# A change to a kernel

A Trainium2 kernel in Tile. Each change is traced through the code before it is run; then its result is given, and at the end why.

## The inputs

From the reference program:

~~~python
D_MODEL = 1024
BATCH = 1
SEQ = 256
DEPTH = 4
N_MIXERS = 3
N_META = 16
NORM_EPS = 1e-6
FOX_HEADS = 16
FOX_HEAD_DIM = D_MODEL // FOX_HEADS
FOX_Q_BLOCK = 128
FOX_IN = 4 * D_MODEL + FOX_HEADS
GLA_HEADS = 4
GLA_DK = D_MODEL // 2 // GLA_HEADS
GLA_DV = D_MODEL // GLA_HEADS
GLA_GATE_RANK = 16
GLA_GATE_NORMALIZER = 16.0
GLA_CHUNK = 64
GLA_QK = GLA_HEADS * GLA_DK
GLA_V = GLA_HEADS * GLA_DV
GLA_IN = 2 * GLA_QK + 2 * GLA_V + GLA_GATE_RANK
GDN_HEADS = 8
GDN_DK = 128
GDN_DV = 128
GDN_CONV = 4
GDN_CHUNK = 64
GDN_CONV_DIM = 2 * GDN_HEADS * GDN_DK + GDN_HEADS * GDN_DV
GDN_IN = GDN_CONV_DIM + GDN_HEADS * GDN_DV + 2 * GDN_HEADS
D_FF = ((-(-8 * D_MODEL // 3) + 255) // 256) * 256
N_FOX = (DEPTH + 2) // 3
N_GLA = (DEPTH + 1) // 3
N_GDN = DEPTH // 3
kernel_name = "fox_gla_gdn_interleaved_hybrid"
_drawn_inputs = setup_inputs
def setup_inputs(seed: int = 0) -> dict:
    key = jax.random.key(seed)
    ks = jax.random.split(key, 24)
    def nrm(k, shape, fan_in):
        return jax.random.normal(k, shape, jnp.float32) * (fan_in ** -0.5)
    def gain(k, shape):
        return 1.0 + 0.02 * jax.random.normal(k, shape, jnp.float32)
    dt = jnp.exp(jax.random.uniform(ks[20], (N_GDN, GDN_HEADS), jnp.float32, np.log(1e-3), np.log(1e-1)))
    return {
        "x": jax.random.normal(ks[0], (BATCH, SEQ, D_MODEL), jnp.float32),
        "meta_tokens": jax.random.normal(ks[1], (N_META, D_MODEL), jnp.float32),
        "norm_mix": gain(ks[2], (DEPTH, D_MODEL)),
        "norm_ffn": gain(ks[3], (DEPTH, D_MODEL)),
        "w_gate_up": nrm(ks[4], (DEPTH, D_MODEL, 2 * D_FF), D_MODEL),
        "w_down": nrm(ks[5], (DEPTH, D_FF, D_MODEL), D_FF),
        "fox_w_in": nrm(ks[6], (N_FOX, D_MODEL, FOX_IN), D_MODEL),
        "fox_b_f": 2.0 + 0.5 * jax.random.normal(ks[7], (N_FOX, FOX_HEADS), jnp.float32),
        "fox_q_gain": gain(ks[8], (N_FOX, FOX_HEAD_DIM)),
        "fox_k_gain": gain(ks[9], (N_FOX, FOX_HEAD_DIM)),
        "fox_w_out": nrm(ks[10], (N_FOX, D_MODEL, D_MODEL), D_MODEL),
        "gla_w_in": nrm(ks[11], (N_GLA, D_MODEL, GLA_IN), D_MODEL),
        "gla_w_alpha2": nrm(ks[12], (N_GLA, GLA_GATE_RANK, GLA_QK), GLA_GATE_RANK),
        "gla_b_alpha": 0.1 * jax.random.normal(ks[13], (N_GLA, GLA_QK), jnp.float32),
        "gla_o_gain": gain(ks[14], (N_GLA, GLA_DV)),
        "gla_w_out": nrm(ks[15], (N_GLA, GLA_V, D_MODEL), GLA_V),
        "gdn_w_in": nrm(ks[16], (N_GDN, D_MODEL, GDN_IN), D_MODEL),
        "gdn_conv_w": nrm(ks[17], (N_GDN, GDN_CONV, 1, GDN_CONV_DIM), GDN_CONV),
        "gdn_a_log": jnp.log(jax.random.uniform(ks[18], (N_GDN, GDN_HEADS), jnp.float32, 1.0, 16.0)),
        "gdn_dt_bias": dt + jnp.log(-jnp.expm1(-dt)),
        "gdn_o_gain": gain(ks[19], (N_GDN, GDN_DV)),
        "gdn_w_out": nrm(ks[21], (N_GDN, GDN_HEADS * GDN_DV, D_MODEL), GDN_HEADS * GDN_DV),
    }
def setup_inputs(seed=0):
    import zlib
    import numpy as np
    out = dict(_drawn_inputs(seed))
    spreads = {}
    factors = {'fox_q_gain': 7.305, 'fox_k_gain': 7.242, 'gla_o_gain': 4.715, 'gdn_o_gain': 7.16}
    for name, (base, spread) in spreads.items():
        noise = np.random.default_rng([zlib.crc32(name.encode()), seed]).standard_normal(out[name].shape)
        drawn = base * np.exp(spread * noise) if base else spread * noise
        out[name] = __import__('jax').numpy.asarray(drawn.astype(out[name].dtype))
    for name, factor in factors.items():
        out[name] = (out[name] * factor).astype(out[name].dtype)
    return out
~~~

## The kernel

This version passes the check below. Parts that the changes do not touch are left out, as marked.

~~~python
from contextlib import ExitStack
import numpy as np
import concourse.bass as bass
import concourse.tile as tile
from concourse import mybir
F32 = mybir.dt.float32
F32R = mybir.dt.float32r
I32 = mybir.dt.int32
AF = mybir.ActivationFunctionType
ALU = mybir.AluOpType
AX = mybir.AxisListType
PSUM = bass.MemoryType.PSUM
DM = 1024
NM = 16
T = 272
TP = 288
DFF = 2816
KD = DM // 128
KF = DFF // 128
EPS = 1e-6
TILES = ((0, 96), (96, 96), (192, 80))
BIG = 1e30
FOX_GROUP = 2
GLA_GROUP = 8
GLA_GATES = 6
GDN_KEYS = 5
GDN_FREE = 19
GDN_XC = 6
GDN_DECAYS = 4
GDN_ORDER = (
# ... lines 31 to 38 left out
OUT_WIDE = 6
KEPT = ("_const_", "_z_", "_wraw_", "_wsp_", "_ps_")
def _layers():
    return (("fox", 0), ("gla", 0), ("gdn", 0), ("fox", 1))
# ... lines 43 to 45 left out
    def cols(c0):
        blocks.append([(0, c0, 128)])
# ... lines 48 to 66 left out
def out_order(kind):
    if kind != "gdn":
        return [(i, k) for i in range(KD) for k in range(KD)]
    return [
        (i, k)
        for i0, i1 in ((0, OUT_WIDE), (OUT_WIDE, KD))
        for k0 in (0, KD // 2)
        for i in range(i0, i1)
        for k in range(k0, k0 + KD // 2)
    ]
# ... lines 77 to 93 left out
    def __init__(self):
        self.parts, self.at, self.n = [], {}, 0
    def add(self, name, a):
        a = np.asarray(a, np.float32)
        full = np.zeros((128, a.shape[1]), np.float32)
        full[: a.shape[0]] = a
        self.at[name] = (self.n, a.shape[1])
        self.n += a.shape[1]
        self.parts.append(full)
    def array(self):
        return np.ascontiguousarray(np.concatenate(self.parts, axis=1))
def col_tiles(v):
    return np.ascontiguousarray(np.asarray(v).reshape(-1, 128).T)
# ... lines 107 to 122 left out
def level_mask(n, m):
    s, t = np.arange(n)[:, None], np.arange(n)[None, :]
    return ((s // (2 * m) == t // (2 * m)) & (s % (2 * m) < m) & (t % (2 * m) >= m)).astype(np.float32)
def shape_consts():
    c = Cols()
    c.add("ident", np.eye(128))
    c.add("ones", np.full((128, 1), 1.0 / DM))
    strip = np.zeros((128, 270))
    strip[:64, 14] = 1.0 / 64
    strip[64:, 15] = 1.0 / 64
    strip[:, 142] = 1.0
    c.add("strip", strip)
    c.add("sel", np.tile(np.eye(32, 16), (4, 1)))
    return c
def fox_mask():
    out = np.zeros((96, 96 + 192 + 272), np.float32)
    at = 0
    for q0, n in TILES:
        w = q0 + n
        t, s = q0 + np.arange(n)[:, None], np.arange(w)[None, :]
        out[:n, at : at + w] = np.where(s > t, BIG, 0.0)
        at += w
    out2 = out.copy()
    out2[:80, :96] = out[16:96, :96]
    out2[80:, :96] = 0.0
    return np.concatenate([out, out2], axis=1)
def gla_masks():
    d = [np.eye(96)]
    for m in (1, 2, 4, 8, 16):
        f = level_mask(96, m).reshape(96, 96 // (2 * m), 2, m)[:, :, 1, :]
        d.append(f.reshape(96, 48))
    return np.concatenate(d, axis=1).astype(np.float32)
def gdn_masks():
    s = np.arange(96)[:, None]
    tri = np.where(s <= np.arange(96)[None, :], 0.0, -BIG)
    return np.concatenate([tri, -level_mask(96, 16).T], axis=1).astype(np.float32)
def resets():
    d = np.ones((128, 4, TP), np.float32)
    for t0, _ in TILES:
        d[:, :, t0] = 0.0
    return d.reshape(128, 4 * TP)
class Ev:
    def __init__(self):
        self.t = None
class Late:
    def __init__(self, at, ins, unit, aps):
        self.at, self.ins, self.unit = at, ins, unit
        self.after, self.marks = {ins.name}, {a.name for a in aps}
class Lane:
    def __init__(self, trunk, eng, fixed, per):
        self.trunk, self.eng, self.fixed, self.per = trunk, eng, fixed, per
        self.busy, self.table = [], ()
        self.order, self.wide, self.late, self.split, self.floor = [], False, [], 0.0, 0.0
    TABLES = {AF.Exp: (AF.Exp, AF.Tanh), AF.Ln: (AF.Ln,), AF.Tanh: (AF.Exp, AF.Tanh), AF.Silu: (AF.Silu, AF.Tanh)}
# ... lines 177 to 211 left out
        before = max([x for x in self.order if x[0] < at], default=None)
# ... lines 213 to 225 left out
        at = 0
        t = ready
        for at, (a, b) in enumerate(self.busy):
# ... lines 229 to 238 left out
    def __init__(self, at, z, evs, lo, done, most):
        self.at, self.nk, self.z, self.evs, self.lo, self.done, self.most = at, len(at), z, evs, lo, done, most
        self.left = list(range(self.nk))
        self.p = None
class Trunk:
    NBANK = 8
    OPEN = 3
    AHEAD = 2
    WBUFS = 3
    RAWS = 3
    LAT = 0.14
    TICK = 3.413
# ... lines 251 to 256 left out
        self.written, self.last, self.held = {}, {}, {}
# ... lines 258 to 266 left out
    def rank(self, t):
        self.tc.cur_priority = 1000 + int(t * 1000)
    def area(self, ap):
        row = ap.ap[0][0]
        lo = ap.offset % row
        p0 = ap.start_partition()
        return p0, p0 + ap.shape[0], lo, lo + 1 + sum((n - 1) * s for s, n in ap.ap[1:] if s > 0)
    def done_at(self, ap):
        t = 0.0 if any(n in ap.tensor.tag for n in KEPT) else self.epoch
        at = self.written.get(ap.name)
        if at:
            p0, p1, lo, hi = self.area(ap)
            for (a, b, c, d), w in at:
                if w > t and a < p1 and p0 < b and c < hi and lo < d:
                    t = w
        return t
    def touch(self, ap, t, write):
        name = ap.name
        self.last[name] = max(t, self.last.get(name, 0.0))
        if write:
            p0, p1, lo, hi = new = self.area(ap)
            at = self.written.setdefault(name, [])
            at[:] = [(o, w) for o, w in at if not (p0 <= o[0] and o[1] <= p1 and lo <= o[2] and o[3] <= hi)]
            at.append((new, t))
    def behind(self, ins, prev):
        info = mybir.DependencyInfo(mybir.DependencyClass.NoSync, mybir.DependencyReason.SCHED_ONLY)
        self.tc.add_manual_dep(ins, prev, info, reason="order")
    def new_pools(self):
        self.late, self.epoch = [], self.now
    def follow(self, ins, aps, before):
        self.late = [w for w in self.late if w.unit not in self.begun]
        if self.s.wide:
            for w in self.late:
                w.after.add(ins.name)
                w.marks.update(a.name for a in aps)
        elif self.late:
            marks = [a.name if a.tensor.tag.startswith(("ps_", "w_", "wh_", "wl_")) else a.tensor.tag for a in aps]
            for w in self.late:
                if before in w.after or any(m in w.marks for m in marks):
                    w.after.add(ins.name)
                    w.marks.update(marks)
    def load(self, out, in_, free=0.0):
        self.issued = max(self.issued, free) + 0.48
        self.rank(self.issued)
        ins = self.nc.sync.dma_start(out, in_)
        self.follow(ins.ins, [out], None)
        self.loaded = max(self.loaded, self.issued + 0.65) + max(0.2, out.free_size() * out.shape[0] * 4 / 360e3)
        self.touch(out, self.loaded + 0.9, True)
    def pe(self, ins, cost, cols, aps, ready):
        if self.prev is not None:
# ... lines 317 to 325 left out
        self.now += cost if self.warm else 2 * cost
        self.touch(aps[0], self.now + 0.07, True)
    def mm(self, out, lhsT, rhs, start=True, stop=True, share=1.0):
        n = out.free_size()
        if lhsT.dtype == F32R:
            cost = max(0.1, n / 2400.0 + 0.003)
        else:
            n *= 4
            cost = max(0.07 + 0.0009 * lhsT.free_size(), n / 2400.0 + 0.003) * share
        ins = self.nc.tensor.matmul(out, lhsT, rhs, start=start, stop=stop)
        self.pe(ins, cost, n * rhs.shape[0] / 128, (out, lhsT, rhs), max(self.done_at(lhsT), self.done_at(rhs)) + self.LAT)
    def tr(self, out, in_):
        n = in_.shape[0]
        ins = self.nc.tensor.transpose(out, in_, self.con("ident")[:n, :n])
        self.pe(ins, 0.11, n, (out, in_), self.done_at(in_) + self.LAT)
    def go(self, gen):
        self.tasks.append([self.now, self.seq, gen, None])
        self.seq += 1
    def set(self, ev, *aps):
        ev.t = max([self.now] + [self.done_at(a) + self.LAT for a in aps])
    def bank(self):
        while not self.room(1):
            yield 0.1
        return self.take()
    def bankn(self, n):
        while not self.room(n):
            yield 0.1
        return [self.take() for _ in range(n)]
    def room(self, n):
        self.freed = [t for t in self.freed if t > self.now]
        return self.banks + len(self.freed) + n <= self.NBANK
    def take(self):
        self.banks += 1
        p = self.psum.tile([128, 512], F32, tag="ps", name="ps")
        self.taken = [p.name] + self.taken[: 2 * self.NBANK]
        for w in self.late:
            if any(o in w.marks for o in self.taken[self.NBANK :]):
                w.marks.add(p.name)
        return p
    def free(self, p):
        self.banks -= 1
        self.freed.append(self.last[p.name] + self.LAT)
    def hold(self, name, n):
        while self.held.get(name, 0) >= n:
            yield 0.1
        self.held[name] = self.held.get(name, 0) + 1
    def drop(self, name):
        self.held[name] -= 1
    def turn(self):
        soon = []
        if not self.warm and self.step(soon):
            return True
        for t in self.tasks:
            at, ev = t[0], t[3]
# ... lines 380 to 388 left out
            except StopIteration:
                self.tasks.remove(t)
                return True
            t[0], t[3] = self.now, None
            if isinstance(r, Ev):
# ... lines 394 to 396 left out
            else:
                for a in r if isinstance(r, tuple) else (r,):
                    t[0] = max(t[0], self.done_at(a) + self.LAT)
            return True
        if self.step(soon):
            return True
        soon += [t for t in self.freed if t > self.now]
        if not soon:
            return False
        self.now = max(self.now, min(soon)) + 1e-6
        return True
    def step(self, soon):
        while True:
            oldest = self.oldest()
            for d in self.open:
                for k in d.left:
# ... lines 413 to 421 left out
                    self.block(d, k, u)
                    return True
            if not self.bg:
                return False
# ... lines 426 to 437 left out
    def oldest(self):
        while self.used.get(self.first, 0) == 8:
            del self.used[self.first]
            self.first += 1
        return self.first
    def when(self, d, k):
        ev = d.evs[k]
        if ev is not None and ev.t is None:
            return None
        u = d.at[k] // 8
        return max(ev.t if ev is not None else 0.0, self.units[u][2] if u in self.units else 0.0)
# ... lines 449 to 452 left out
        wh, wl, _ = self.units[u]
# ... lines 454 to 469 left out
    def make_unit(self):
        w = self.wraw.tile([128, 1024], F32, tag="w", name="w")
        slot = self.nunit % self.RAWS
        self.load(w, self.io["w"][self.nunit], self.read[slot])
        wh = self.wsp.tile([128, 1024], F32R, tag="wh", name="wh")
        wl = self.wsp.tile([128, 1024], F32R, tag="wl", name="wl")
        self.touch(wh, self.ended[self.nunit % self.WBUFS], True)
        self.s.wide = self.v.wide = True
        self.s.activation(wh, w, AF.Copy)
        self.v.tensor_sub(wl, w, wh)
# ... lines 480 to 482 left out
        self.nunit += 1
    def dense(self, z, evs, nk, done, lo=0, wait=True):
        at = range(self.nblock, self.nblock + nk)
        self.bg.append(Dense(at, z, evs, lo, self.after(self.rs_ev, done) if wait else done, self.OPEN))
        self.nblock += nk
    def after(self, ev, done):
        def f(p):
            yield ev
            yield from done(p)
        return f
    def drain(self, cond=None):
        while not (cond and cond()):
            if not self.turn():
                break
        if cond is None:
            assert not self.tasks and not self.bg and not self.open, (len(self.tasks), len(self.bg), self.banks, self.freed)
        else:
            assert cond(), (len(self.tasks), len(self.bg), self.banks, self.freed, self.now)
    def par(self, name, i=0, rows=128, n=1, base=0):
        at, _ = self.pcols.at[name]
        return self.par_t[base : base + rows, at + i : at + i + n]
    def con(self, name):
        at, n = self.ccols.at[name]
        return self.con_t[:, at : at + n]
    def rsqrt(self, pool, out, m, scale=1.0, rest=False):
        shp = [m.shape[0], m.shape[1]]
        v = self.v
        def t(n):
            return pool.tile(shp, F32, tag="rq" + n, name="rq" + n, bufs=1)
        yield from self.hold("rq", 1)
        y0, a, b = t("0"), t("1"), t("2")
        v.tensor_scalar(y0.bitcast(I32), m.bitcast(I32), -0.5, float(0x5F1FFFF9), ALU.mult, ALU.add)
        c = 0.703952253
        v.tensor_mul(a, y0, y0)
        v.tensor_mul(a, a, m)
        if rest:
            yield a
        v.scalar_tensor_tensor(y0, a, 2.38924456, y0, ALU.subtract, ALU.mult)
        v.tensor_mul(a, y0, y0)
        v.scalar_tensor_tensor(a, a, c * c, m, ALU.mult, ALU.mult)
        if rest:
            yield a
        v.scalar_tensor_tensor(b, a, 10.0 / 3.0, a, ALU.subtract, ALU.mult)
        v.tensor_scalar(b, b, 5.0, -0.375 * c * scale, ALU.add, ALU.mult)
        v.tensor_mul(out, b, y0)
        self.drop("rq")
    def parts(self, t):
        return [t[:, k] for k in range(t.shape[1])]
    def norm_part(self, k, gain):
        self.norm_z(k, gain)
        self.norm_sum(k)
    def norm_z(self, k, gain):
        h = self.h[:, k]
        if k == 0:
            self.new = [self.parts(self.zp.tile([128, KD, T], F32R, tag=n, name=n)) for n in ("zh", "zl")]
        zh, zl = self.new[0][k], self.new[1][k]
        g = self.par(gain, k)
        self.s.activation(zh, h, AF.Copy, scale=g)
        self.v.scalar_tensor_tensor(zl, h, g, zh, ALU.mult, ALU.subtract)
        self.set(self.z_ev[k], zl, zh)
    def norm_sum(self, k):
        sq = self.zp.tile([128, T], F32, tag="nsq", name="nsq", bufs=2)
        self.s.activation(sq, self.h[:, k], AF.Square)
        if k == 0:
            self.acc = sq
        else:
            acc = self.zp.tile([128, T], F32, tag="nacc", name="nacc", bufs=2)
            self.v.tensor_add(acc, self.acc, sq)
            self.acc = acc
    def norm_end(self):
        yield self.acc
        p = yield from self.bank()
        self.mm(p[:, :T], self.con("ones").to_broadcast([128, 128]), self.acc)
        self.v.tensor_scalar(self.ms, p[:, :T], EPS, None, ALU.add)
        self.free(p)
        yield from self.rsqrt(self.zp, self.rs, self.ms, rest=True)
        self.set(self.rs_ev)
    def next_norm(self):
        self.z_ev = [Ev() for _ in range(KD)]
        self.rs_ev = Ev()
        self.ms = self.zp.tile([128, T], F32, tag="ms", name="ms")
        self.rs = self.zp.tile([128, T], F32, tag="rs", name="rs", bufs=2)
    def split(self, hi, lo, x):
        self.s.activation(hi, x, AF.Copy)
        self.v.tensor_sub(lo, x, hi)
# ... lines 568 to 570 left out
            def f(p):
                self.v.tensor_add(self.h[:, i, lo:T], self.h[:, i, lo:T], p[:, lo:T])
                self.free(p)
                if gain:
                    self.norm_part(i, gain)
                    if i == KD - 1:
                        yield from self.norm_end()
                if store:
                    nc.sync.dma_start(self.io["out"][i], self.h[:, i, NM:T])
                return
                yield
# ... lines 582 to 590 left out
    def hilo_rows(self, st, x, r0):
        n = x.shape[0]
        hi, lo = st[r0 : r0 + n], st[32 - r0 : 32 - r0 + n]
        self.v.tensor_copy(hi, x)
        self.v.tensor_sub(lo, x, hi)
    def pick(self, rows, h, n=128):
        return self.sel[rows, h : h + 1].to_broadcast([rows.stop - rows.start, n])
    def rows_tile(self, pool, name, n=T, rows=128, bufs=None):
        st = pool.tile([128, n], F32R, tag=name, name=name, bufs=bufs)[:rows]
        self.v.tensor_scalar(st, self.con_t[:rows, 0:1].to_broadcast([rows, n]), 0.0, None, ALU.mult)
        return st
    def log1p_exp(self, pool, x, n, tags, bufs=None):
        shp = [x.shape[0], n]
        e, u, l = (pool.tile(shp, F32, tag=s, name="l1p", bufs=bufs) for s in tags)
        self.v.scalar_tensor_tensor(e, x, -1.0, x, ALU.mult, ALU.min)
        self.s.activation(e, e, AF.Exp)
        self.v.tensor_scalar(u, e, 1.0, None, ALU.add)
        self.s.activation(l, u, AF.Ln)
        self.v.scalar_tensor_tensor(e, u, 1.0, e, ALU.subtract, ALU.subtract)
        yield e
        self.v.tensor_scalar(u, u, -0.5, 1.5, ALU.mult, ALU.add)
        self.v.tensor_mul(e, e, u)
        yield e
        self.v.tensor_sub(l, e, l)
        yield l
    def ready(self, kind, last):
        cx = ExitStack()
        pp = cx.enter_context(self.tc.tile_pool(name="pre" + kind, bufs=1))
        v = self.v
        if kind == "fox":
            w = sum(t0 + n for t0, n in TILES)
            mask = pp.tile([96, w], F32, tag="mask", name="mask")
            self.load(mask, self.io["fmask"][:, (w if last else 0) : (2 * w if last else w)])
            self.pre = mask
        elif kind == "gla":
            mask = pp.tile([96, 96 + 5 * 48], F32, tag="mask", name="mask")
            self.load(mask, self.io["gmask"])
            wa = pp.tile([16, 512], F32, tag="wa", name="wa")
            self.load(wa, self.io["wa"])
            self.pre = mask, wa
        else:
            half = pp.tile([96, 96], F32, tag="half", name="half")
            self.load(half, self.io["dmask"][:, 96:192])
            tri = self.zp.tile([128, T], F32, tag="nsq", name="tri", bufs=2)[:96, :96]
            self.load(tri, self.io["dmask"][:, 0:96])
            dmask = pp.tile([96, 176], F32R, tag="mask", name="mask")
            v.tensor_copy(dmask[:, 0:96], tri)
            v.tensor_copy(dmask[:, 96:176], tri[:, 0:80])
            eye = pp.tile([96, 96], F32R, tag="eye", name="eye")
            v.tensor_copy(eye, self.con("ident")[:96, :96])
            bs = self.rows_tile(pp, "bs")
            brs = self.rows_tile(pp, "brs", T, 128)
            self.pre = half, dmask, eye, bs, brs
        return cx
    def ffn(self, lo, gain, store):
        z, evs, rs = self.new, self.z_ev, self.rs
        self.new_pools()
        with self.tc.tile_pool(name="ffn", bufs=1) as ap, self.tc.tile_pool(name="ffe", bufs=3) as ep:
            ah = ap.tile([128, KF, T], F32R, tag="ah", name="ah")
            al = ap.tile([128, KF, T], F32R, tag="al", name="al")
            a_ev = [Ev() for _ in range(KF)]
            s2s = {}
            def gate(j):
                def f(p):
                    t = ep.tile([128, T], F32, tag="t", name="t")
                    self.v.tensor_mul(t[:, lo:], p[:, lo:T], rs[:, lo:])
                    self.free(p)
                    self.s.activation(t[:, lo:], t[:, lo:], AF.Silu)
                    s2 = ep.tile([128, T], F32, tag="s2", name="s2")
                    self.v.tensor_mul(s2[:, lo:], t[:, lo:], rs[:, lo:])
                    s2s[j] = s2
                    return
                    yield
                return f
            def up(j):
                def f(p):
                    a = ep.tile([128, T], F32, tag="a", name="a")
                    self.v.tensor_mul(a[:, lo:], p[:, lo:T], s2s[j][:, lo:])
                    self.free(p)
                    self.split(ah[:, j, lo:], al[:, j, lo:], a[:, lo:])
                    self.set(a_ev[j], ah[:, j], al[:, j])
                    return
                    yield
                return f
            for j in range(KF):
                self.dense(z, evs, KD, gate(j), lo)
                self.dense(z, evs, KD, up(j), lo)
            self.drain(lambda: len(self.bg) <= 2)
            if gain:
                self.next_norm()
            self.add_out((self.parts(ah), self.parts(al)), a_ev, KF, gain, lo, store)
            self.drain(lambda: not self.bg and not self.open)
    def fox(self, j, lo, gain):
        v, s, g = self.v, self.s, self.g
        z, zev, rs, ms = self.new, self.z_ev, self.rs, self.ms
        ident = self.con("ident")
        qt = [(max(t0, lo), t0 + n) for t0, n in TILES]
        offs, w = [], 0
        for t0, n in TILES:
            offs.append(w)
            w += t0 + n
        self.new_pools()
        with ExitStack() as cx:
            cp = cx.enter_context(self.tc.tile_pool(name="foxc", bufs=1))
            tp = cx.enter_context(self.tc.tile_pool(name="foxt", bufs=2))
            mask = self.pre
            qg = cp.tile([128, 1], F32, tag="qg", name="qg")
            v.tensor_scalar(qg, self.par(f"fox_qg{j}"), -0.125, None, ALU.mult)
            kg = self.par(f"fox_kg{j}")
            cs_ev = Ev()
            qk_ev = [Ev() for _ in range(KD)]
            v_ev = [Ev() for _ in range(KD)]
            o_ev = [Ev() for _ in range(KD)]
            oh_ev = [Ev() for _ in range(KD)]
            raws, vs, csx = {}, {}, {}
            osb = cp.tile([128, KD, T], F32, tag="osb", name="osb")
            oh = cp.tile([128, KD, T], F32R, tag="oh", name="oh")
            ol = cp.tile([128, KD, T], F32R, tag="ol", name="ol")
            def f_done(p):
                x = cp.tile([16, T], F32, tag="fx", name="fx")
                v.tensor_mul(x, p[:16, :T], rs[:16])
                self.free(p)
                v.tensor_scalar(x, x, self.par(f"fox_bf{j}", rows=16), None, ALU.add)
                *_, l = self.log1p_exp(tp, x, T, ("mm", "y", "mm"))
                v.scalar_tensor_tensor(x, x, 0.0, l, ALU.min, ALU.add)
                one = cp.tile([16, T], F32, tag="one", name="one")
                g.memset(one, 1.0)
                c = cp.tile([16, T], F32, tag="fc", name="fc")
                v.tensor_tensor_scan(c, one, x, 0.0, ALU.mult, ALU.add)
                cs = self.rows_tile(cp, "cs", T + 288, 128)
                for r in (0, 64):
                    self.hilo_rows(cs[r : r + 64, :T], c, 0)
                v.tensor_copy(cs[:, T : T + 96], cs[:, 0:96])
                v.tensor_copy(cs[:, T + 96 : T + 288], cs[:, 0:192])
                csx[0] = cs
                self.set(cs_ev, cs)
                return
                yield
            ssqs = {}
            GP = FOX_GROUP
            def qk_done(jp, which):
                grp, i = jp // GP, 2 * (jp % GP) + which
                def f(p):
                    raw = tp.tile([128, T], F32, tag=f"raw{i}", name="raw", bufs=2)
                    s.activation(raw, p[:, :T], AF.Copy)
                    sq = tp.tile([128, T], F32, tag="sq", name="sq", bufs=3)
                    s.activation(sq, p[:, :T], AF.Square)
                    self.free(p)
                    raws[jp, which] = raw
                    yield sq
                    if i == 0:
                        ssqs[grp] = yield from self.bank()
                    ssq = ssqs[grp]
                    n = 4 * GP
                    self.mm(ssq[:, :T], self.con("strip")[:, 14 - 2 * i : 142 - 2 * i], sq, i == 0, i == 2 * GP - 1)
                    if i == 2 * GP - 1:
                        mm = tp.tile([n, T], F32, tag="mm", name="mm")
                        v.scalar_tensor_tensor(mm, ms[:n], EPS, ssq[:n, :T], ALU.mult, ALU.add)
                        self.free(ssq)
                        y = tp.tile([n, T], F32, tag="y", name="y")
                        yield from self.rsqrt(self.zp, y, mm)
                        ys = self.rows_tile(tp, "ys")
                        self.hilo_rows(ys, y, 0)
                        yield ys
                        for i2 in range(2 * GP):
                            jq = grp * GP + i2 // 2
                            p = yield from self.bank()
                            self.mm(p[:, :T], self.sel2[:, i2], ys)
                            r = raws[jq, i2 % 2]
                            v.scalar_tensor_tensor(r, r, kg if i2 % 2 else qg, p[:, :T], ALU.mult, ALU.mult)
                            self.free(p)
                            if i2 % 2:
                                self.set(qk_ev[jq], r, raws[jq, 0])
                return f
            def v_done(jp):
                def f(p):
                    vt = tp.tile([128, T], F32, tag="vt", name="vt")
                    v.tensor_mul(vt, p[:, :T], rs)
                    self.free(p)
                    yield vt
                    pv = yield from self.bank()
                    for i3, (t0, n) in enumerate(TILES):
                        self.tr(pv[:n, i3 * 128 : i3 * 128 + 128], vt[:, t0 : t0 + n])
                    vsb = tp.tile([96, 3, 128], F32, tag="v", name="vsb", bufs=2 * GP)
                    s.activation(vsb[:, 0:2].rearrange("p a b -> p (a b)"), pv[:96, 0:256], AF.Copy)
                    s.activation(vsb[:80, 2], pv[:80, 256:384], AF.Copy)
                    self.free(pv)
                    vs[jp] = vsb
                    self.set(v_ev[jp], vsb)
                return f
            def attend(jp):
                yield cs_ev
                yield qk_ev[jp]
                yield v_ev[jp]
                if jp:
                    yield s_ev[jp - 1]
                cs = csx[0]
                qn, kn, vsb = raws[jp, 0], raws[jp, 1], vs[jp]
                pa0, pb0, pa1, pb1 = yield from self.bankn(4)
                pa, pb = (pa0, pa1), (pb0, pb1)
                R = [slice(64 * hh, 64 * hh + 64) for hh in range(2)]
                for hh in range(2):
                    r, hd = R[hh], 2 * jp + hh
                    self.mm(pa[hh][:96, :288], self.pick(r, hd, 96), cs[r, T : T + 288], True, False)
                    self.mm(pb[hh][:80, :T], self.pick(r, hd, 80), cs[r, :T], True, False)
                sm = [tp.tile([96, w], F32, tag="sm", name="sm") for _ in range(2)]
                pr = [tp.tile([96, w], F32, tag="pr", name="pr", bufs=4) for _ in range(2)]
                mn, su, ri = ([tp.tile([96, 3], F32, tag=t, name=t) for _ in range(2)] for t in ("mn", "su", "ri"))
                views = [[], []]
                for i3, (a, b) in enumerate(qt):
                    nq = b - a
                    for hh in range(2):
                        src = (pa[hh][:nq, 0:96], pa[hh][:nq, 96:288], pb[hh][:nq, :T])[i3]
                        self.mm(src, qn[R[hh], a:b], kn[R[hh], :b], False, i3 > 0)
                        views[hh].append((slice(0, nq), slice(offs[i3], offs[i3] + b), src))
                for hh in range(2):
                    for i3, (rows, cols, src) in enumerate(views[hh]):
                        v.tensor_tensor_reduce(sm[hh][rows, cols], src, mask[rows, cols], 1.0, BIG, ALU.add, ALU.min, mn[hh][rows, i3 : i3 + 1])
                    for i3, (rows, cols, src) in enumerate(views[hh]):
                        s.activation(pr[hh][rows, cols], sm[hh][rows, cols], AF.Exp, bias=mn[hh][rows, i3 : i3 + 1], scale=-1.0, accum_out=su[hh][rows, i3 : i3 + 1])
                    for i3, (rows, cols, src) in enumerate(views[hh]):
                        v.reciprocal(ri[hh][rows, i3 : i3 + 1], su[hh][rows, i3 : i3 + 1])
                        v.tensor_scalar(pr[hh][rows, cols], pr[hh][rows, cols], ri[hh][rows, i3 : i3 + 1], None, ALU.mult)
                self.free(pa0)
                self.free(pa1)
                self.set(s_ev[jp])
                yield pr[0]
                pts, pt2 = [], []
                for hh in range(2):
                    pt = yield from self.bank()
                    for i3, (a, b) in enumerate(qt):
                        for k3 in range(i3 + 1):
                            t0, n = TILES[k3]
                            src = pr[hh][: b - a, offs[i3] + t0 : offs[i3] + t0 + n]
                            if k3 == 0:
                                dst = pt[:n, a:b]
                            elif k3 == 1:
                                dst = pt[:n, T + a - 96 : T + b - 96]
                            else:
                                dst = pb[hh][:n, T : T + 80]
                            self.tr(dst, src)
                    x = tp.tile([96, 448], F32, tag="pts", name="pts")
                    x2 = tp.tile([80, 80], F32, tag="pt2", name="pt2")
                    s.activation(x[:, lo:], pt[:96, lo:448], AF.Copy)
                    v.tensor_copy(x2, pb[hh][:80, T : T + 80])
                    self.free(pt)
                    self.free(pb[hh])
                    pts.append(x)
                    pt2.append(x2)
                    if hh == 0:
                        yield pr[1]
                po = yield from self.bank()
                for i3 in range(3):
                    for hh in range(2):
                        r = R[hh]
                        if i3 == 0:
                            self.mm(po[r, lo:T], vsb[:96, 0, r], pts[hh][:, lo:T], True, False, 0.5)
                        elif i3 == 1:
                            self.mm(po[r, 96:T], vsb[:96, 1, r], pts[hh][:, T:448], False, False, 0.5)
                        else:
                            self.mm(po[r, 192:T], vsb[:80, 2, r], pt2[hh], False, True, 0.5)
                s.activation(osb[:, jp, lo:], po[:, lo:T], AF.Copy, scale=0.5)
                self.free(po)
                self.set(o_ev[jp], osb[:, jp])
            s_ev = [Ev() for _ in range(KD)]
            def gate_done(jp):
                def f(p):
                    gt = tp.tile([128, T], F32, tag="gt", name="gt", bufs=3)
                    v.tensor_mul(gt[:, lo:], p[:, lo:T], rs[:, lo:])
                    self.free(p)
                    s.activation(gt[:, lo:], gt[:, lo:], AF.Tanh, scale=0.5)
                    yield o_ev[jp]
                    og = tp.tile([128, T], F32, tag="og", name="og")
                    v.scalar_tensor_tensor(og[:, lo:], gt[:, lo:], 1.0, osb[:, jp, lo:], ALU.add, ALU.mult)
                    self.split(oh[:, jp, lo:], ol[:, jp, lo:], og[:, lo:])
                    self.set(oh_ev[jp], oh[:, jp], ol[:, jp])
                return f
# ... lines 868 to 881 left out
    def gla(self, j, lo, gain):
        v, s, g = self.v, self.s, self.g
        z, zev, rs = self.new, self.z_ev, self.rs
        W = 4 * TP
        self.new_pools()
        with ExitStack() as cx:
            kp = cx.enter_context(self.tc.tile_pool(name="glak", bufs=1))
            tp = cx.enter_context(self.tc.tile_pool(name="glat", bufs=2))
            cx1 = cx.enter_context(ExitStack())
            cp = cx1.enter_context(self.tc.tile_pool(name="glac", bufs=1))
            lp = cx1.enter_context(self.tc.tile_pool(name="glal", bufs=2))
            mask, wa = self.pre
            rst = lp.tile([128, W], F32, tag="qe", name="rst")
# ... lines 895 to 897 left out
            def flat(a):
                return a.rearrange("p a b -> p (a b)")
            def t4(pool, name):
                return pool.tile([128, 4, TP], F32, tag=name, name=name)
            b, q, k = (t4(cp, n) for n in ("b", "q", "k"))
            kes = [t4(cp, f"ke{i}") for i in range(2)]
            for t in kes:
                g.memset(flat(t), 0.0)
            at = [kp.tile([96, 4, TP - t0], F32, tag=f"at{t0}", name="at") for t0, _ in TILES]
            vsb = [kp.tile([n, KD, 128], F32, tag=f"v{t0}", name="vsb") for t0, n in TILES]
            sr = kp.tile([128, KD, T], F32, tag="sr", name="sr")
# ... lines 909 to 912 left out
            def a_done(p):
                al = cp.tile([16, T], F32, tag="al", name="al")
# ... lines 915 to 919 left out
                for hd in range(4):
# ... lines 921 to 923 left out
                    self.free(p)
                for l in self.log1p_exp(lp, flat(xg), W, ("d", "e", "d")):
                    yield l
                v.scalar_tensor_tensor(flat(xg), flat(xg), 0.0, l, ALU.min, ALU.add)
# ... lines 928 to 930 left out
            def qk_done(hd, dst, cst, ev):
                def f(p):
                    v.scalar_tensor_tensor(dst[:, hd, :T], p[:, :T], cst, rs, ALU.mult, ALU.mult)
                    self.free(p)
                    if hd == 0:
                        g.memset(dst[:, :, T:], 0.0)
                    self.set(ev[hd], dst[:, hd])
                    return
                    yield
                return f
            def v_done(i):
                def f(p):
                    vt = tp.tile([128, T], F32, tag="vt", name="vt")
                    v.tensor_mul(vt, p[:, :T], rs)
                    self.free(p)
                    yield vt
                    pv = yield from self.bank()
                    for i3, (t0, n) in enumerate(TILES):
                        self.tr(pv[:n, i3 * 128 : i3 * 128 + 128], vt[:, t0 : t0 + n])
                    for i3, (t0, n) in enumerate(TILES):
                        s.activation(vsb[i3][:, i], pv[:n, i3 * 128 : i3 * 128 + 128], AF.Copy)
                    self.free(pv)
                    self.set(v_ev[i], *(t[:, i] for t in vsb))
                return f
            def r_done(i):
                def f(p):
                    v.tensor_mul(sr[:, i], p[:, :T], rs)
                    self.free(p)
                    s.activation(sr[:, i], sr[:, i], AF.Silu)
                    self.set(r_ev[i], sr[:, i])
                    return
                    yield
                return f
            def blk(a, half, m):
                return a.rearrange("p h (n x c) -> p (h n) x c", x=2, c=m)[:, :, half, :]
            def tl(a, x, y):
                return a.rearrange("p h (i c) -> p (h i) c", c=96)[:, :, x:y]
            def decays(d, ke, q_span, k_span):
                e, qe = t4(lp, "e"), t4(lp, "qe")
                s.activation(flat(e), flat(d), AF.Exp, scale=1.0 / 16.0)
                v.tensor_mul(q_span(qe), q_span(q), q_span(e))
                v.tensor_mul(k_span(ke), k_span(k), k_span(e))
                return qe
            levels = ["diag", 1, 2, 4, 8, 16, 32, 64, "far"]
            done_ev = [Ev() for _ in levels]
            def level(li):
# ... lines 977 to 1058 left out
                if count[0] == len(levels) - 1:
                    cx1.close()
                    self.new_pools()
                    post[0] = cx.enter_context(self.tc.tile_pool(name="glav", bufs=1))
# ... lines 1063 to 1067 left out
            def out(i):
# ... lines 1069 to 1074 left out
                obs[i] = post[0].tile([128, T], F32, tag="ob", name="ob", bufs=KD)
# ... lines 1076 to 1078 left out
                sq = tp.tile([128, T], F32, tag="sq", name="sq", bufs=3)
# ... lines 1080 to 1090 left out
            def wrap(grp):
                yield s_ev[grp]
                mm = tp.tile([8, T], F32, tag="mm", name="mm")
                v.tensor_scalar(mm, banks[grp][:8, :T], 1.0 / 256.0, EPS, ALU.mult, ALU.add)
                self.free(banks[grp])
                yield from self.out_norm(
                    lambda n: post[0].tile([128, T], F32R, tag=n, name=n, bufs=KD), tp, mm, obs, g_ev, oh_ev,
                    range(GLA_GROUP * grp, GLA_GROUP * grp + GLA_GROUP), lambda i: i // 2 % (GLA_GROUP // 2))
# ... lines 1099 to 1116 left out
    def finish(self, oh_ev, gain, lo, order=None):
        self.oh_ready = False
        self.next_norm()
        self.add_out((self.oh, self.ol), oh_ev, KD, gain, lo, order=order)
        self.drain(lambda: not self.bg and not self.open)
    def gated(self, i, ob, o_ev, sr, r_ev, g_ev, col):
        yield o_ev[i]
        yield r_ev[i]
        self.v.scalar_tensor_tensor(ob[i], ob[i], col, sr[:, i], ALU.mult, ALU.mult)
        self.set(g_ev[i], ob[i])
    def out_norm(self, new, tp, mm, ob, g_ev, oh_ev, tiles, row):
        v = self.v
        y = self.zp.tile([128, T], F32, tag="nsq", name="y", bufs=2)[:8]
        yield from self.rsqrt(self.zp, y, mm)
        ys = self.rows_tile(self.zp, "nacc", bufs=2)
        self.hilo_rows(ys, y, 0)
        for i in tiles:
            self.oh[i], self.ol[i] = new("oh"), new("ol")
        self.oh_ready = True
        yield ys
        for i in tiles:
# ... lines 1138 to 1141 left out
            og = tp.tile([128, T], F32, tag="vt", name="og")
# ... lines 1143 to 1147 left out
    def gdn(self, j, lo, gain):
# ... lines 1149 to 1151 left out
        H = 8
        self.new_pools()
        with ExitStack() as cx:
            cp = cx.enter_context(self.tc.tile_pool(name="gdnc", bufs=1))
            tp = cx.enter_context(self.tc.tile_pool(name="gdnt", bufs=2))
            cx1 = cx.enter_context(ExitStack())
            gp = cx1.enter_context(self.tc.tile_pool(name="gdng", bufs=1))
            half_mask, dmask, eye, bs, brs = self.pre
            be = gp.tile([128, T], F32, tag="be", name="be")
            rc = gp.tile([96, 3, 128], F32, tag="rc", name="rc")
            rk = gp.tile([96, 24], F32, tag="rk", name="rk")
            ga, gl, gx = (gp.tile([96, 1056], F32, tag="g", name=n, bufs=3) for n in ("ga", "gl", "gx"))
            d01, l01 = (gp.tile([96, H, 448], F32, tag=n, name=n) for n in ("d01", "l01"))
            d2, l2 = (gp.tile([80, H, 80], F32, tag=n, name=n) for n in ("d2", "l2"))
            xm, xt = ([gp.tile([96, H, 96], F32, tag=f"{n}{i3}", name=n) for i3 in range(3)] for n in ("xm", "xt"))
            sr = cp.tile([128, KD, T], F32, tag="sr", name="sr")
# ... lines 1168 to 1173 left out
            def ab_done(p):
                x = tp.tile([128, T], F32, tag="q", name="ax", bufs=9)[:8]
# ... lines 1176 to 1178 left out
                s.activation(be, be, AF.Tanh, scale=0.5)
                for l in self.log1p_exp(tp, x, T, "qqq", bufs=9):
                    yield l
                v.scalar_tensor_tensor(x, x, 0.0, l, ALU.max, ALU.subtract)
                ea = gp.tile([8, 1], F32, tag="ea", name="ea")
# ... lines 1184 to 1186 left out
                b = tp.tile([128, T], F32, tag="q", name="b", bufs=9)[:8]
# ... lines 1188 to 1191 left out
                rr = tp.tile([128, T], F32, tag="q", name="rr", bufs=9)
# ... lines 1193 to 1207 left out
            def scaled_in(p):
                yield from self.hold("xc", GDN_XC)
                xc = tp.tile([128, 3 + T], F32, tag="xc", name="xc", bufs=GDN_XC)
                g.memset(xc[:, 0:3], 0.0)
                v.tensor_mul(xc[:, 3:], p[:, :T], rs)
                self.free(p)
                return xc
            def conv(tidx, xc, dst, silu=True):
                w = self.par("gdn_cw", 4 * tidx, n=4)
                yc = tp.tile([128, T], F32, tag="yc", name="yc", bufs=3) if silu else dst
                s.activation(yc, xc[:, 3:], AF.Copy, scale=w[:, 3:4])
                for i in (2, 1, 0):
                    v.scalar_tensor_tensor(yc, xc[:, i : i + T], w[:, i : i + 1], yc, ALU.mult, ALU.add)
                self.drop("xc")
                if silu:
                    s.activation(dst, yc, AF.Silu)
            def square(src):
                sq = tp.tile([128, T], F32, tag="sq", name="sq", bufs=4)
                s.activation(sq, src, AF.Square)
                return sq
            def row_sum(name, i, sq):
                if i % 4 == 0:
                    bank[name] = yield from self.bank()
                self.mm(bank[name][:, :T], self.con("strip")[:, 142 - i % 4 : 270 - i % 4], sq, i % 4 == 0, i % 4 == 3)
                self.drop("sq")
            def decay():
# ... lines 1234 to 1242 left out
                for i0 in range(0, H, GDN_DECAYS):
                    ps = yield from self.bankn(GDN_DECAYS)
                    for i, p in enumerate(ps, i0):
                        self.mm(p[:96, 0:T], self.pick(slice(0, 128), i, 96), bs, True, False)
                        self.mm(p[:96, T:448], self.pick(slice(0, 128), i, 96), bs[:, 96:], False, False)
                        self.mm(p[:96, 0:96], eye, dmask[:, 0:96], False, False)
                        self.mm(p[:96, T:448], eye, dmask, False, True)
                    for i, p in enumerate(ps, i0):
                        for out, c0, n, i3, kind in (
# ... lines 1252 to 1258 left out
            def k_done(i):
                def f(p):
                    yield b_ev
                    kt[i] = tp.tile([128, T], F32, tag="k", name="k", bufs=8)
# ... lines 1263 to 1274 left out
                    if i == H - 1:
                        pk = bank["k"]
                        mk = gp.tile([96, 24], F32, tag="mk", name="mk")
# ... lines 1278 to 1280 left out
                        self.free(pk)
                        yield from self.rsqrt(self.zp, rk, mk)
                        yield rk
                        p = yield from self.bank()
# ... lines 1285 to 1293 left out
            def scaled(i, p, p2, t01, t2):
                c = slice(i, i + 1)
                v.scalar_tensor_tensor(t01[:, i, 0:T], p[:96, 0:T], rk[:, c], d01[:, i, 0:T], ALU.mult, ALU.mult)
                v.scalar_tensor_tensor(t01[:, i, T:448], p[:96, T:448], rk[:, 8 + i : 9 + i], d01[:, i, T:448], ALU.mult, ALU.mult)
                v.scalar_tensor_tensor(t2[:, i], p2[:80, 0:80], rk[:80, 16 + i : 17 + i], d2[:, i], ALU.mult, ALU.mult)
                self.free(p)
                self.free(p2)
            def gram(i):
# ... lines 1302 to 1306 left out
                kb = tp.tile([128, T], F32, tag="yc", name="kb", bufs=3)
# ... lines 1308 to 1321 left out
            def place(n, q):
                return 16 if n == 80 and q == 2 else 32
            def inverse():
# ... lines 1325 to 1339 left out
                tmp = gp.tile([96, 3, 128], F32, tag="vn", name="tmp", bufs=3).rearrange("p i c -> p (i c)")
# ... lines 1341 to 1361 left out
            def merge(grp, i3):
# ... lines 1363 to 1366 left out
                ym = gp.tile([96, 1056], F32, tag="g", name="ym", bufs=3)[:, 0:384].rearrange("p (h c) -> p h c", h=4)
# ... lines 1368 to 1371 left out
                def half(a, hf):
                    return a[..., :nn].rearrange("p (n x c) -> p n x c", x=2, c=m)[:, :, hf, :]
# ... lines 1374 to 1428 left out
            def q_done(i):
                def f(p):
                    xc = yield from scaled_in(p)
                    yield in_ev
                    t = tp.tile([128, T], F32, tag="q", name="q", bufs=9)
# ... lines 1434 to 1438 left out
                    if i % 4 == 3:
                        pq = bank[f"q{i // 4}"]
                        wq[i // 4] = gp.tile([8, T], F32, tag=f"wq{i // 4}", name="wq")
# ... lines 1442 to 1453 left out
            def v_done(i):
                def f(p):
# ... lines 1456 to 1458 left out
                    vt = tp.tile([128, T], F32, tag="vt", name="vt")
# ... lines 1460 to 1463 left out
                    vb = gp.tile([96, 384], F32, tag=f"vb{i}", name="vb").rearrange("p (i c) -> p i c", i=3)
# ... lines 1465 to 1473 left out
            def solve(i):
# ... lines 1475 to 1481 left out
                vn = gp.tile([96, 3, 128], F32, tag="vn", name="vn", bufs=3)
# ... lines 1483 to 1495 left out
                po = yield from self.bank()
                self.mm(po[:, 0:T], vn[:96, 0], d01[:, i, 0:T], True, False)
                self.mm(po[:, 96:T], vn[:96, 1], d01[:, i, T:448], False, False)
                self.mm(po[:, 192:T], vn[:80, 2], d2[:, i], False, True)
                obs[i] = tp.tile([128, T], F32, tag="q", name="ob", bufs=9)
                s.activation(obs[i], po[:, :T], AF.Copy)
# ... lines 1502 to 1510 left out
            def wrap(grp):
                yield s_ev[grp]
                mm = self.zp.tile([128, T], F32, tag="nsq", name="mm", bufs=2)[:8]
# ... lines 1514 to 1516 left out
                if grp == 0:
                    for e in a_ev:
                        yield e
                    def new(n):
                        return tp.tile([128, T], F32R, tag="k", name=n, bufs=8)
                else:
                    cx1.close()
                    self.new_pools()
                    post = cx.enter_context(self.tc.tile_pool(name="gdno", bufs=1))
                    def new(n):
                        return post.tile([128, T], F32R, tag=n, name=n, bufs=4)
                yield from self.out_norm(
                    new, tp, mm, obs, g2_ev, oh_ev, range(4 * grp, 4 * grp + 4), lambda i: i % 4)
            def r_done(i):
                def f(p):
                    v.tensor_mul(sr[:, i], p[:, :T], rs)
                    self.free(p)
                    for e in d_ev:
                        yield e
                    s.activation(sr[:, i], sr[:, i], AF.Silu)
                    self.set(r_ev[i], sr[:, i])
                return f
# ... lines 1539 to 1556 left out
    def run(self):
        nc, tc = self.nc, self.tc
        self.new_pools()
        with ExitStack() as cx:
            cp = cx.enter_context(tc.tile_pool(name="const", bufs=1))
            self.zp = cx.enter_context(tc.tile_pool(name="z", bufs=1))
            self.wraw = cx.enter_context(tc.tile_pool(name="wraw", bufs=self.RAWS))
            self.wsp = cx.enter_context(tc.tile_pool(name="wsp", bufs=self.WBUFS))
            self.psum = cx.enter_context(tc.tile_pool(name="ps", bufs=self.NBANK, space=PSUM))
            self.h = cp.tile([128, KD, T], F32, name="h")
            self.par_t = cp.tile([128, self.pcols.n], F32, name="par")
            self.con_t = cp.tile([128, self.ccols.n], F32, name="con")
            self.sel = cp.tile([128, 16], F32R, name="sel")
            self.sel2 = cp.tile([128, 4, 128], F32R, name="sel2")
# ... lines 1571 to 1582 left out
            def start():
                for k in range(KD):
                    self.norm_z(k, f"g_mix{self.layers[0][0]}")
                for k in range(KD):
                    self.norm_sum(k)
                self.v.tensor_copy(self.sel, self.con("sel"))
                pairs = self.con("sel")[:, 0:8].rearrange("p (i a) -> p i a", a=2)
                self.v.tensor_copy(
                    self.sel2.rearrange("p i (a b) -> p i a b", a=2), pairs[:, :, :, None].to_broadcast([128, 4, 2, 64]))
                yield from self.norm_end()
# ... lines 1593 to 1621 left out
def kernel(**inputs):
# ... lines 1623 to 1628 left out
    io = {
        k: nc.dram_tensor(f"in_{k}_dram", v.shape, mybir.dt.from_np(v.dtype), kind="ExternalInput").ap()
        for k, v in arrays.items()
    }
    io["out"] = nc.dram_tensor("out_0_dram", (KD, 128, T - NM), F32, kind="ExternalOutput").ap()
# ... lines 1634 to 1639 left out
~~~

## The check

Each version is built for the chip and then run in the instruction-level simulator with its race detector on. The run must end, and the outputs must be finite and agree with the reference within bounds. A version can fail by a data race, a semaphore race, a deadlock, NaN or inf, wrong values, a read of memory that it has not written, or a refusal by the build. The simulator fills memory that was never written with NaN and refuses most reads of bytes that still belong to an earlier tile. Tile gives a tile its slot at its first write; tiles of one tag take their slots in the order in which the code first writes them, while other ready work may be reordered; a deadlock over slots is found when the kernel is built.

## Change 1, to the kernel above

~~~diff
--- before.py
+++ after.py
@@ -711,21 +711,23 @@
                 v.tensor_mul(x, p[:16, :T], rs[:16])
                 self.free(p)
                 v.tensor_scalar(x, x, self.par(f"fox_bf{j}", rows=16), None, ALU.add)
-                *_, l = self.log1p_exp(tp, x, T, ("mm", "y", "mm"))
+                for l in self.log1p_exp(tp, x, T, ("mm", "y", "mm")):
+                    yield l
                 v.scalar_tensor_tensor(x, x, 0.0, l, ALU.min, ALU.add)
+                yield x
                 one = cp.tile([16, T], F32, tag="one", name="one")
                 g.memset(one, 1.0)
                 c = cp.tile([16, T], F32, tag="fc", name="fc")
                 v.tensor_tensor_scan(c, one, x, 0.0, ALU.mult, ALU.add)
+                yield c
                 cs = self.rows_tile(cp, "cs", T + 288, 128)
                 for r in (0, 64):
                     self.hilo_rows(cs[r : r + 64, :T], c, 0)
+                    yield cs
                 v.tensor_copy(cs[:, T : T + 96], cs[:, 0:96])
                 v.tensor_copy(cs[:, T + 96 : T + 288], cs[:, 0:192])
                 csx[0] = cs
                 self.set(cs_ev, cs)
-                return
-                yield
             ssqs = {}
             GP = FOX_GROUP
             def qk_done(jp, which):
@@ -748,7 +750,7 @@
                         v.scalar_tensor_tensor(mm, ms[:n], EPS, ssq[:n, :T], ALU.mult, ALU.add)
                         self.free(ssq)
                         y = tp.tile([n, T], F32, tag="y", name="y")
-                        yield from self.rsqrt(self.zp, y, mm)
+                        yield from self.rsqrt(self.zp, y, mm, rest=True)
                         ys = self.rows_tile(tp, "ys")
                         self.hilo_rows(ys, y, 0)
                         yield ys
~~~

### Trace

1. Hunk 1, `f_done`: the list drain `*_, l = self.log1p_exp(...)` becomes a loop that yields each value. Further yields follow `x`, `c` and each `hilo_rows` on `cs`. The tail `return` / `yield` goes. Touched: tags "mm" and "y" of `tp` (bufs=2), and "fx", "one", "fc", "cs" of `cp`. Hunk 2, `qk_done`: `rsqrt` gets `rest=True`. Touched: "rq0..2" of `zp` (bufs=1), `mm` and `y`.

2. Is `f_done` still a generator, and is `l` the right value? It holds real yields. `log1p_exp` yields `e`, `e`, `l`; after the loop the name holds the third item, as `*_, l` gave. The next line `v.scalar_tensor_tensor(x, x, 0.0, l, ALU.min, ALU.add)` reads the same tile. The arithmetic is unchanged.

3. Are the yielded objects accepted? Each is a tile or view, as in `yield ys` and `yield self.acc`. `turn` handles non-events with `self.done_at(a)`. `cs` comes from `rows_tile` with `[:rows]`, the same form as `ys`.

4. Can a consumer meet a half-built `cs`? `attend` begins with `yield cs_ev`, and reads `csx[0]` after it. Both `csx[0] = cs` and `self.set(cs_ev, cs)` come after the two copies into columns 272:368 and 368:560. For r=0 the rows written are 0:16 and 32:48; for r=64 they are 64:80 and 96:112. The zero fill of all 128 rows precedes them. No early reader exists.

5. Does a suspended `f_done` lose `p` or `rs`? `self.free(p)` follows the first multiply, before any yield. `rs` is not read after that. `x`, `one`, `c`, `cs` have one allocation each in `cp`.

6. Can the shared "rq" tiles interleave? With `rest=True`, a suspended `rsqrt` keeps `y0, a, b` live across two yields. Entry is `yield from self.hold("rq", 1)`, and `self.drop("rq")` comes only after `v.tensor_mul(out, b, y0)`. A second group or `norm_end` loops on 0.1 until the drop, and writes its "rq" tiles later in code order. The holder yields only tile `a`, so its resume depends on a time, never on another holder. No circular hold.

7. Slots of "mm" and "y" in `f_done`: `e` takes an mm slot, `u` a y slot, `l` the other mm slot. All three first writes happen before the first new yield. Before the change their last reads also came with no task between. Now `qk_done` may write its `mm` while `e` and `l` are live. Its first write would need `e`'s slot, and `e` is still to be read by `v.tensor_mul(e, e, u)` and `v.tensor_sub(l, e, l)`. If the Vector lane orders that `mm` write before those reads, they would wait on each other: a slot deadlock at build.

8. How near is that? The `mm` of a group comes at `i == 2 * GP - 1`, the fourth block. A block is eight k-chunks, each at least one matmul of about 0.116 us; with hi/lo splits perhaps three, near 2.8 us per block, so about 11 us per group. `f_done` holds `e` and `l` for two activations, possible table loads (1.28 us each plus drain), and about six Vector operations near 0.4 us: roughly 6 to 8 us. If the gate block precedes the q/k blocks, `e` and `l` are finished before the first `mm`. The dense order of fox (868 to 881), `_in_cols`, and the ordering part of the Lane call are left out, so the overlap is not shown by printed lines.

9. The opposite overlap: `qk_done` suspended in `rsqrt` with `mm` live when `f_done` starts. `e` takes the free slot and `l` waits on the group's `mm`. The Vector reads of `mm` in `rsqrt` do not need `l`. `scalar_tensor_tensor(e, u, 1.0, e, ...)` does not need it either. The Scalar write of `l` waits, then passes, as long as no work behind it feeds those reads.

10. `y` of a group: `tile()` runs before `rsqrt`, but the first write is the last multiply there. Under the hold, groups write `y` one after another; each `y` is read at once by `hilo_rows`. Two slots suffice for groups in turn. "ys" is still written after `y` with its fill first.

11. Do later q/k groups overrun `raws` (bufs=2 per tag)? The added rests postpone `qk_ev` by a few Vector latencies. Group 2 needs group 0's slots, some blocks later. Which blocks stand between is in left-out lines. The delay is small against about 11 us per group.

12. Weighing: data, semaphores and initialization stay intact, and no operand form is new. The riskiest new access is a group's `mm` first write while `e` and `l` are suspended; it is kept apart by the trigger `i == 2 * GP - 1` and the short life of `e` and `l`, a closing by time rather than by a guard. A deadlock over slots is the only ranked failure, and it is possible, not shown. The forecast is a pass with real doubt.

Verdict before the run: it passes the check (chance of passing: 64 in 100).

### Result

The version deadlocked.

~~~text
DeadlockException: Deadlock detected!
Tile mm_382 (needed by I-383, InstTensorScalarPtr from kernel.py::204) is waiting for a slot of tag 'mm' (without tag= or offset=, a tile's tag is its name) of pool 'foxt' (bufs=2); all of that tag's slots are held by l1p_331, l1p_333.
Tile w_539 (needed by I-540, InstDMACopy from kernel.py::311) is waiting for a slot of tag 'w' (without tag= or offset=, a tile's tag is its name) of pool 'wraw' (bufs=3); all of that tag's slots are held by w_406, w_441, w_494.
If the tiles on a line above must be live at the same time, raise bufs= for their tag or give some of them another tag.
  line 1636, in kernel: with tile.TileContext(nc) as tc:
~~~

## Trying a fix

Step 7 found it: mm_382 is a q/k group's `mm`; l1p_331 and l1p_333 are `e` and `l` of `f_done`, holding both "mm" slots across the new yields. The w_539 line likely follows from the blocked Vector order. `f_done` needs slots that no q/k group shares.

~~~diff
--- before.py
+++ after.py
@@ -712,5 +712,5 @@
                 self.free(p)
                 v.tensor_scalar(x, x, self.par(f"fox_bf{j}", rows=16), None, ALU.add)
-                for l in self.log1p_exp(tp, x, T, ("mm", "y", "mm")):
+                for l in self.log1p_exp(cp, x, T, ("l1e", "l1u", "l1l")):
                     yield l
                 v.scalar_tensor_tensor(x, x, 0.0, l, ALU.min, ALU.add)
~~~

Three own tags in `cp`, each with one tile, leave "mm" and "y" to the q/k groups alone, so a suspended `f_done` cannot hold a group's slot. The cost is 3 x 272 x 4 = 3264 bytes per partition, which the printed fox tiles seem to leave room for. The new rests may still expose another slot wait, in "raw" or "rq"; left-out lines decide that, but a pass is likelier. Chance of passing: 77 in 100.

The patched version passed the check.

The run confirms that separate slots remove the wait; the patched version was not run on a chip. That the w_539 line follows from the first is borne out, since both waits went with one edit, though its link through the Vector order is a guess at left-out lines. The patch cures the fault and keeps every yield of the change, giving up 3264 bytes per partition. No run tested `rest=True` alone.

## Why change 1 failed

The deciding rule comes from the code and the message: two slots, three tiles, and no `hold` over them. Before the change, `*_, l = ...` drained the generator in one go, so no other task was traced between the first write of `e` and the last read of `l`. That unbroken stretch protected the shared tag, and the added `yield l` opens it. The wait becomes a deadlock only where the `mm` write stands ahead of the remaining uses of `e` and `l`; the reported deadlock shows that it did, while the Lane lines that set the order are left out.

On a chip. The build stops while the instructions are being ordered, so no program exists and nothing reaches a chip.

The trace in hindsight. Step 7 named the very cycle, and step 8 set it aside by estimate: "If the gate block precedes the q/k blocks, `e` and `l` are finished before the first `mm`." The condition was not shown. Printed code already undercuts it: `dense` by default wraps `done` in `self.after(self.rs_ev, done)`, so a continuation may start at `rs_ev`, well after its block's matmuls, and `OPEN = 3` suggests that several blocks may stand open. Which fox blocks use that default is in left-out lines, but a distance in matmul time is no guard.

Step 12's claim that the `mm` write "is kept apart by the trigger" is false; the step called this "a closing by time rather than by a guard" and still forecast a pass. Step 6 shows the contrast: "rq" has `hold("rq", 1)`, whereas "mm" has no hold. Step 6 is wrong on one detail: `b` is not live across the two yields, since its first write comes after the second. Step 9 ended on an unproved condition ("as long as no work behind it feeds those reads"); the run did not show that order. In the patched version neither overlap on "mm" between these two tasks can occur.

To carry over. When a change adds yields while tiles are live, list every other task that first-writes the same tags, on any engine; unless a hold, an event, separate tags or enough `bufs` keep them apart, count a slot deadlock as possible and do not rule it out by a time estimate.
